# A change to a kernel

A Trainium2 kernel in raw Bass. Each change is traced through the code before it is run; then its result is given, and at the end why.

## The inputs

From the reference program:

~~~python
D_MODEL = 1024
BATCH = 1
SEQ = 256
DEPTH = 1
HEAD_DIM = 64
FOX_HEADS = D_MODEL // 2 // HEAD_DIM
RWKV_HEADS = D_MODEL // 2 // HEAD_DIM
FOX_WIDTH = FOX_HEADS * HEAD_DIM
RWKV_WIDTH = RWKV_HEADS * HEAD_DIM
D_MIX = FOX_WIDTH + RWKV_WIDTH
Q_BLOCK = 128
RMS_EPS = 1e-6
LNX_EPS = 64e-5
DECAY_LORA = max(32, int(round(1.8 * D_MODEL ** 0.5 / 32)) * 32)
ICLR_LORA = max(32, int(round(1.8 * D_MODEL ** 0.5 / 32)) * 32)
GATE_LORA = max(32, int(round(0.6 * D_MODEL ** 0.8 / 32)) * 32)
FOX_SPLITS = [FOX_WIDTH, FOX_WIDTH, FOX_WIDTH, FOX_WIDTH, FOX_HEADS, FOX_HEADS, FOX_HEADS]
RWKV_SPLITS = [RWKV_WIDTH, RWKV_WIDTH, RWKV_WIDTH, DECAY_LORA, ICLR_LORA, GATE_LORA]
FOX_COLS = sum(FOX_SPLITS)
RWKV_COLS = sum(RWKV_SPLITS)
D_IN_PROJ = FOX_COLS + RWKV_COLS
FORGET_BIAS_MEAN = 3.0
N_EXPERTS = 64
N_GROUPS = 8
TOPK_GROUPS = 4
TOP_K = 6
D_EXPERT = 256
D_SHARED = 256
ROUTED_SCALE = 2.5
EXPERT_BLOCK = 256
GROUP_HEADS = 4
N_GROUPS_2 = 4
N_IN = sum(IN_SIZES)
def setup_inputs(seed=0):
    out = dict(first_inputs(seed))
    for name, value in second_inputs(seed + 1).items():
        if name != "x":
            out[name + "_2"] = value
    return out
def setup_inputs(seed=0):
    import zlib
    import numpy as np
    out = dict(_drawn_inputs(seed))
    spreads = {}
    factors = {'fox_qn_g': 3.002,
     'fox_kn_g': 3.23,
     'rw_decay_up': 12.095,
     'mlstm_norm_2': 3.22,
     'hgrn_norm_2': 3.206,
     'ffn_conv_b_2': 8.0,
     'fox_on_g': 3.223,
     'rw_lnx_g': 3.026,
     'rw_lnx_b': 5.112}
    for name, (base, spread) in spreads.items():
        noise = np.random.default_rng([zlib.crc32(name.encode()), seed]).standard_normal(out[name].shape)
        drawn = base * np.exp(spread * noise) if base else spread * noise
        out[name] = jnp.asarray(drawn.astype(out[name].dtype))
    for name, factor in factors.items():
        out[name] = (out[name] * factor).astype(out[name].dtype)
    return out
~~~

## The kernel

This version passes the check below. Parts that the changes do not touch are left out, as marked.

~~~python
import math
from contextlib import ExitStack
import concourse.bass as bass
import numpy as np
from concourse import mybir
F32 = mybir.dt.float32
I32 = mybir.dt.int32
F32R = mybir.dt.float32r
ALU = mybir.AluOpType
ACT = mybir.ActivationFunctionType
AX = mybir.AxisListType
P = 128
T = 2
D = 1024
KT = D // P
BANK = 512
# ... lines 17 to 109 left out
def build(nc, A, consts, out):
# ... lines 111 to 114 left out
    ctx = ExitStack()
    def sb(name, shape, stack=ctx):
        return stack.enter_context(nc.sbuf_tensor(name, shape, F32))
    def stack_i32(stack, name, shape):
        return stack.enter_context(nc.sbuf_tensor(name, shape, I32))
    def stack_r(stack, name, shape):
        return stack.enter_context(nc.sbuf_tensor(name, shape, F32R))
    def sem(name):
        return ctx.enter_context(nc.semaphore(name))
    with ctx:
        RING = 2
        def with_low(name, shape, stack=ctx, low_shape=None):
            with ExitStack() as first:
                whole = sb(name, shape, first)
            return whole, stack_r(stack, name + "_12", low_shape or shape)
        ring, w_low = with_low("ring", [P, RING, KT * BANK + BANK])
# ... lines 131 to 136 left out
        ones = sb("ones", [1, P])
# ... lines 138 to 149 left out
        ada_sums = ring[:, 0, 0:4 * D]
        late_slot = (ring[:, 1, 0:2 * D], ring[:, 1, 2 * D:4 * D])
        h_scale, h_shift, norm1_cols = small[:, 24:32], small[:, 32:40], small[:, 40:48]
        rw_stack = ExitStack()
# ... lines 154 to 160 left out
        side_stack = ExitStack()
        with ExitStack() as ada:
            ada_ring = sb("ada_ring", [P, ADA_RING, 4 * BANK], ada)
        AUG = HD + 2
        with ExitStack() as before_heads:
# ... lines 166 to 177 left out
        wkv_stack = ExitStack()
# ... lines 179 to 189 left out
        with ExitStack() as in_heads:
# ... lines 191 to 203 left out
        p2_stack = ExitStack()
# ... lines 205 to 211 left out
        par_stack = ExitStack()
        with ExitStack() as shared:
# ... lines 214 to 221 left out
        moe_stack = ExitStack()
# ... lines 223 to 239 left out
        router_w = in_spare(P, KT, EXPERTS)
        router_b = in_spare(P, EXPERTS)
        score = in_spare(P, T, EXPERTS)
        sel = in_spare(P, T, EXPERTS)
        rt = in_spare(P, 6, T, EXPERTS)
        wts = in_spare(P, T, EXPERTS)
        assert taken[0] <= 2 * D
        taken[0] = 4 * D
        maskT = in_spare(EXPERTS, T * P)
        rankT = in_spare(EXPERTS, T * P)
        wtsT = in_spare(EXPERTS, T * P)
        of_chunk = in_spare(EXPERTS, 2, NC)
        assert taken[0] <= 6 * D
        rc = sb("rc", [P, 16], moe_stack)
        place = sb("place", [P, T, NC], moe_stack)
        weight = sb("weight", [P, T, NC], moe_stack)
        expert_of = stack_i32(moe_stack, "expert_of", [1, NC])
        tail_i = stack_i32(moe_stack, "tail_i", [1, 1])
        def gate_up_of(a, k):
            return a.rearrange("p (g k n) -> p g k n", g=2, k=KT)[:, :, k, :]
        def by_row(a, n):
            return a.rearrange("p (j k) -> p j k", k=n)
        def by_chunk(a, n):
            return a.rearrange("p (k j) -> p j k", k=n)
        xn_high = gains2_12[:, 2:4, :]
        hg_first = spare[:, 4 * D:4 * D + 12 * P].rearrange("p (k s c) -> p k s c", k=KT // 2, s=3)
        hg_last = xT[:, 0:KT // 2, :].rearrange("p k (s c) -> p k s c", s=2)
        y_high = mod_12[:, SC, :]
        y_low = xT_low[:, KT // 2:KT, :].rearrange("p k c -> p (k c)")
        pick = mod_12[:, SH, 0:BANK].rearrange("p (t c) -> p t c", t=T)
        putT = mod_12[:, SH, BANK:D].rearrange("p (b t c) -> p b t c", b=2, t=T)
        slot_w = rc[:, 10:12]
        silu_g = silu_c[:, 4:8, :].rearrange("p (t b) c -> p t (b c)", t=T)
        act_e = tmp[:, 0:BANK].rearrange("p (t c) -> p t c", t=T)
        act_eT = tmp[:, BANK:D].rearrange("p (t k c) -> p t k c", t=T, k=D_E // P)
        put = silu_c[:, 0:4, :].rearrange("p (b t) c -> p b t c", b=2)
        moe_stack.close()
# ... lines 277 to 282 stand in the diff
        e_row = sb("e_row", [GH, 2, T * P], mix_stack)
        qT2 = sb("qT2", [P, 2, T * P], mix_stack)
        kT2 = sb("kT2", [P, 2, T * P], mix_stack)
        v_aug = sb("v_aug", [P, T, GH, HD + 1], mix_stack)
        sc2 = sb("sc2", [P, 2, 3 * P], mix_stack)
        pr2 = sb("pr2", [P, 2, 3 * P], mix_stack)
        wT2 = sb("wT2", [P, 2, 3 * P], mix_stack)
        hg = sb("hg", [P, 5, T, GW], mix_stack)
        LF, HQ, HK, QK, HS = range(5)
        ex2 = sb("ex2", [P, 2, T * GW], mix_stack)
        fT = sb("fT", [P, 2, T * P], mix_stack)
        at = mod[:, SH, :].rearrange("p (a i c) -> p a i c", a=2, i=4)
        atx = mod[:, SC, 0:BANK].rearrange("p (a i c) -> p a i c", a=2, i=2)
        mem = (silu_c[:, :, :].rearrange("p k c -> p (k c)"), mod[:, GT, :])
        ckT = silu_c[:, :, :].rearrange("p (h b) c -> p h (b c)", h=CH)
        cv = mod[:, GT, :].rearrange("p (t c) -> p t c", t=T)
        mix_stack.close()
        end_stack = ExitStack()
        hbuf = sb("hbuf", [P, T, D], end_stack)
        cqT = sb("cqT", [P, CH, T * P], end_stack)
        scx = sb("scx", [P, 2, T, 2 * P], end_stack)
        prx = sb("prx", [P, 2, T, 2 * P], end_stack)
        prxT = sb("prxT", [P, 2, 4 * P], end_stack)
        cs = sb("cs", [P, 6, T * CH], end_stack)
        end_stack.close()
        par_stack.close()
        ffn_stack = ExitStack()
        hbuf_f = xn
        gateT = sb("gateT", [P, 2, 2, 2 + T * P], ffn_stack)
        convT = silu_c[:, :, :].rearrange("p (b i c) x -> p b i (c x)", b=2, i=2)
        siluT = mod[:, GT, :].rearrange("p (b i c) -> p b i c", b=2, i=2)
        actT, act_low = with_low("actT", [P, FT_TILES, T * P], ffn_stack)
        w_high = stack_r(ffn_stack, "w_high", [P, RING, KT * BANK])
        act_high = stack_r(ffn_stack, "act_high", [P, FT_TILES, T * P])
        xT_high = mod_12[:, 0:2, :].rearrange("p a (k c) -> p (a k) c", c=T * P)
        ffn_stack.close()
        p2_stack.close()
        bank = [ctx.enter_context(nc.psum_tensor(f"bank{i}", [P, BANK], F32)) for i in range(8)]
        w_full = [sem(f"w_full{i}") for i in range(RING)]
        lin_mm = sem("lin_mm")
# ... lines 323 to 356 left out
        vec_chain = sem("vec_chain")
# ... lines 358 to 447 left out
        in_high_made = sem("in_high_made")
# ... lines 449 to 460 left out
        def job(kind, w, lo, n, kt=KT, bias=None):
            dst = lambda slot: ring[:, slot, 0:kt * n].rearrange("p (k n) -> p k n", k=kt)
            parts = [(dst, A[w].rearrange("(k p) n -> p k n", p=P)[:, :, lo:lo + n])]
            if bias is not None:
                parts.append((lambda slot: ring[0:1, slot, KT * BANK:KT * BANK + n],
# ... lines 466 to 476 left out
        IN2_SLOT = len(jobs) + 1
        job("in2", "w_in_2", N_IN2 * BANK, IN2 - N_IN2 * BANK, bias="b_in_2")
        for w in ("w_ck_2", "w_cv_2"):
            job("cross", w, 0, CW)
        for h in range(2):
            job("mix", "w_mix_out_2", h * BANK, BANK)
        job("cross", "w_cq_2", 0, CW)
        job("co", "w_co_2", 0, D, kt=CW // P)
        J_OUT = len(IN_JOBS)
        N_OUT = dict(co=4)
        ROW_OF = (gate1, mod[:, SH, :], mod[:, SC, :], mod[:, GT, :])
        N_ROWS = 2 * len(ROW_OF)
        outputs = {}
        for j, (kind, *_rest) in enumerate(jobs):
            for t in range(N_OUT.get(kind, T)):
                outputs[(j, t)] = len(outputs)
            if j == J_OUT - 1:
                for i in range(N_ROWS):
                    outputs[(("row", i), 0)] = len(outputs)
            if kind == "in2":
                for i in range(N_IN2):
                    for t in range(T):
                        outputs[(("in2", i), t)] = len(outputs)
        for i in range(FF_JOBS):
            outputs[(len(jobs) + i, 0)] = len(outputs)
        J_IN2 = J_OUT + 2
        N_LATE = 4
        N_P2 = len(GAINS) - N_LATE - 2 + len(ROWS) + 3 + 2 + 1 + len(CONST_2)
        J_CK, J_CV, J_MIX = (J_IN2 + 1 + i for i in range(3))
        J_CQ, J_CO = J_MIX + 2, J_MIX + 3
        J_FFN = J_CO + 1
        assert J_FFN == len(jobs)
        UNIT = KT * 256
        units = []
        for i in range(FF_JOBS):
            for part in range(2):
                lo = part * D_FF + i * 256
                units.append((KT, A["w_ffn_in_2"].rearrange("(k p) n -> p k n", p=P)[:, :, lo:lo + 256]))
        for i in range(0, FT_TILES, 2):
# ... lines 516 to 521 stand in the diff
        def of_unit(a, u, lo=0, n=UNIT):
            lo += u % 2 * UNIT
            return a[:, (J_FFN + u // 2) % RING, lo:lo + n]
        def lin_bank(o):
            return o % 2 + 2 * (o in [outputs[(J_OUT + 1, t)] for t in range(T)]
                                or o in [outputs[(("row", i), 0)] for i in range(N_ROWS)])
        def after(j, t=0):
            return outputs[(j, t)] + 1
        def last_of(j):
            return after(j, N_OUT.get(jobs[j][0], T) - 1)
        TP_H = 0
        TP_AUG = 5
        TP_LORA = TP_AUG + 8
        TP_PROB = TP_LORA + 2
        TP_TIL = TP_PROB + HEADS
        TP_Y = TP_TIL + 8
        SC_CUMF = 0
        SC_FOX = (1, 2, 3, 4, 8, 12, 13, 15)
        SC_LORA = (5, 9)
        SC_CUM = (14, 16, 17)
        SC_GRAM = 18
        SC_ROUTER = SC_GRAM + 21
        SC_ROUTE = SC_ROUTER + 1
        SC_G2 = SC_ROUTE + 4
        SC_ML = SC_G2 + 1
        SC_MOBA = SC_ML + 2 * GH
        SC_HG = SC_MOBA + GH
        SC_X = SC_HG + 3 * (LEVELS + 1)
        TP_H2 = TP_Y + 4
        TP_IN2 = TP_H2 + 4
        TP_MEM = TP_IN2 + 4
        TP_ML = TP_MEM + 4
        TP_MOBA = TP_ML + 4
        TP_P2 = TP_MOBA + 2
        TP_HG = TP_P2 + GH
        TP_Y2 = TP_HG + LEVELS + 1
        TP_XN = TP_Y2 + 4
# ... lines 559 to 568 left out
        def _(sp):
            def stream(first, last):
                for j in range(first, last):
                    if j >= RING:
                        if J_IN2 < j <= J_IN2 + RING:
                            sp.wait_ge(lin_mm, after(("in2", N_IN2 - 1), T - 1))
                        else:
                            sp.wait_ge(lin_mm, last_of(j - RING))
                    for dst, src in jobs[j][4]:
                        sp.dma_start(dst(j % RING), src).then_inc(w_full[j % RING], 16)
# ... lines 579 to 606 left out
            def experts_of_pair(parity, e, gu_free, dn_free):
                gu_free()
                for c in range(2):
                    gate_up(ring[:, c, 0:GU_W] if parity == 0 else gu_odd[:, c, :],
# ... lines 611 to 632 left out
            for u in range(2 * N_IN2):
# ... lines 634 to 642 left out
                sp.dma_start(of_half(ring, u).rearrange("p (k n) -> p k n", n=BANK),
                             w[:, u % 2 * KT // 2:(u % 2 + 1) * KT // 2, c]).then_inc(full, 16)
                if u % 2:
                    sp.dma_start(ring[0:1, (IN2_SLOT + u // 2) % RING, KT * BANK:KT * BANK + BANK],
                                 A["b_in_2"][c].rearrange("(a n) -> a n", a=1)).then_inc(full, 16)
            stream(J_IN2 + 1, len(jobs))
            for u, (k, src) in enumerate(units):
# ... lines 650 to 657 left out
                sp.dma_start(of_unit(ring, u).rearrange("p (k n) -> p k n", k=k), src).then_inc(unit_full[u % 4], 16)
# ... lines 659 to 662 left out
        def _(act):
            chain = [0]
            def link(ins):
                chain[0] += 1
                ins.then_inc(act_chain, 1)
                act.wait_ge(act_chain, chain[0])
# ... lines 669 to 681 left out
            def lin_copy(j, t, dst):
                act.wait_ge(lin_mm, after(j, t))
                act.activation(dst, bank[lin_bank(outputs[(j, t)])][:, 0:jobs[j][2]], ACT.Copy).then_inc(lin_evac, 1)
            def lin_copy_heads(j, i, dst):
                act.wait_ge(lin_mm, after(j, i))
                act.activation(dst[:, 2 * i:2 * i + 2, :],
                               bank[outputs[(j, i)] % 2][:, :].rearrange("p (h c) -> p h c", h=2), ACT.Copy)\
# ... lines 689 to 702 left out
            for j in range(RING):
# ... lines 704 to 774 left out
            def scale_late(n):
                for u in range(late_n[0], late_n[0] + n):
                    act.wait_ge(ada_full[1 + u % 2], 16 * (u // 2 + 2))
                    act.activation(late_slot[u % 2], late_slot[u % 2], ACT.Copy,
# ... lines 779 to 808 left out
            for t in range(T):
                if t:
                    for i in range(N_ROWS):
                        act.wait_ge(lin_mm, after(("row", i)))
                        act.activation(ROW_OF[i // 2][:, i % 2 * BANK:(i % 2 + 1) * BANK],
                                       bank[lin_bank(outputs[(("row", i), 0)])][:, :], ACT.Copy).then_inc(lin_evac, 1)
                act.wait_ge(u_mm, 3 * t + 1)
                act.activation(rhs_u[:, 0, :], bank[2][:, :], ACT.Copy).then_inc(u_evac, 1)
                act.wait_ge(u_mm, 3 * t + 2)
                act.activation(rhs_u[:, 1, :], bank[3][:, :], ACT.Copy).then_inc(u_evac, 1)
                act.wait_ge(u_mm, 3 * t + 3)
                act.activation(y_rw[:, t, :], bank[2][:, :], ACT.Copy).then_inc(u_evac, 1)
# ... lines 821 to 830 left out
            for t in range(T):
                act.activation(xn_high[:, t, :], xn[:, t, :], ACT.Copy).then_inc(xn_high_made, 1)
# ... lines 833 to 840 left out
            for t in range(T):
                act.wait_ge(actT_mm, t + 1)
                act.activation(act_eT[:, t, :, :], bank[6 + t][:, 0:D_E].rearrange("p (k c) -> p k c", c=P),
                               ACT.Copy).then_inc(actT_copied, 1)
            def gathered(step, dst):
                for h in range(2):
                    act.wait_ge(gather_mm, step * 2 + h + 1)
                    act.activation(dst[:, 2 * h:2 * h + 2, :, :],
                                   bank[6 + h][:, :].rearrange("p (k s c) -> p k s c", k=2, s=2), ACT.Copy)\
                        .then_inc(gather_copied, 1)
            def move_odd():
                act.activation(hg_first[:, :, 1, :], hg_first[:, :, 2, :], ACT.Copy).then_inc(odd_moved, 1)
# ... lines 853 to 859 left out
            with act.Fori(0, QUADS) as i:
                for parity in range(2):
# ... lines 862 to 871 left out
                    act.activation(act_eT[:, 0, :, :], bank[5][:, 0:D_E].rearrange("p (k c) -> p k c", c=P),
                                   ACT.Copy).then_inc(actT_copied, 1)
                    act.wait_ge(spread_mm, p + 3)
                    for h in range(2):
                        act.wait_ge(down_mm, p * 2 + 1 + h)
                        act.activation(y_high[:, h * BANK:(h + 1) * BANK], bank[6 + h][:, :], ACT.Copy)\
                            .then_inc(y_copied, 1)
            with act.Fori(0, tail) as j:
                act.wait_ge(gu_mm, j * 2 + (PAIRS + 4))
                act.activation(silu_g[:, 0, :], bank[4][:, 0:D_E], ACT.Silu).then_inc(gate_act, 1)
                for h, dst in enumerate((hg_first, hg_last)):
                    act.wait_ge(gather_mm, j * 2 + (2 * PAIRS + 5 + h))
                    act.activation(dst[:, :, 0, :], bank[6 + h][:, :].rearrange("p (k c) -> p k c", c=P), ACT.Copy)\
                        .then_inc(gather_copied, 1)
                act.wait_ge(actT_mm, j + (PAIRS + 3))
                act.activation(act_eT[:, 0, :, :], bank[5][:, 0:D_E].rearrange("p (k c) -> p k c", c=P),
                               ACT.Copy).then_inc(actT_copied, 1)
                act.wait_ge(spread_mm, j + (PAIRS + 3))
                for h in range(2):
                    act.wait_ge(down_mm, j * 2 + (2 * PAIRS + 1 + h))
                    act.activation(y_high[:, h * BANK:(h + 1) * BANK], bank[6 + h][:, :], ACT.Copy)\
                        .then_inc(y_copied, 1)
            act.sem_inc(experts_copied, 1)
            for i, name in enumerate(GAINS):
                if 2 <= i < len(GAINS) - N_LATE:
                    act.dma_start(gain_of(i), bcast(A[name])).then_inc(p2_loaded, 16)
            for i, name in enumerate(ROWS):
                act.dma_start(rows2[:, i, :], bcast(A[name])).then_inc(p2_loaded, 16)
            for i in range(3):
                act.dma_start(rows2[:, 3 + i, :], bcast(A["sconv_w_2"][i])).then_inc(p2_loaded, 16)
            act.dma_start(conv_w[:, :, :], A["ffn_conv_w_2"]).then_inc(p2_loaded, 16)
            act.dma_start(conv_b[:, :], A["ffn_conv_b_2"]).then_inc(p2_loaded, 16)
            act.wait_ge(rel_made, 1)
            act.dma_start(rel[0:BUCKETS, :], A["rel_bias_2"]).then_inc(p2_loaded, 16)
            for name in CONST_2:
                act.dma_start(cst[name][:, :], consts[name]).then_inc(p2_loaded, 16)
            squares([x[:, 1, :]], [xn[:, 1, :]])
            rstd(small[:, 18:20], small[:, 16:18])
            act.wait_ge(x2_ready, 1)
            for t in range(T):
                act.dma_start(mem[t], A["mem_2"][t * P:(t + 1) * P, :]).then_inc(mem_loaded, 16)
            for i in range(len(GAINS) - N_LATE, len(GAINS)):
                act.dma_start(gain_of(i), bcast(A[GAINS[i]])).then_inc(late_gains, 16)
            squares([x[:, 1, :]], [xn[:, 1, :]])
# ... lines 916 to 921 stand in the diff
            act.wait_ge(tp_evac, TP_IN2 + 4)
# ... lines 923 to 928 stand in the diff
                if i < N_IN2 - 1:
                    in_high(2 * i + 2)
                    in_high(2 * i + 3)
                if i == 0:
                    rstd(small[:, 18:20], small[:, 16:18])
                for t in range(T):
                    act.wait_ge(lin_mm, after(("in2", i), t))
                    act.activation(z2[:, t, i * BANK:(i + 1) * BANK], bank[lin_bank(outputs[(("in2", i), t)])][:, :],
                                   ACT.Copy).then_inc(lin_evac, 1)
                if i == M_F // BANK:
                    act.wait_ge(lin_evac, after(("in2", i), 1))
                    f = ms[:, 0, :].rearrange("p (t h) -> p t h", t=T)
                    link(act.activation(f, z2[:, :, M_F:M_F + GH], ACT.Abs))
                    link(act.activation(ms[:, 1, :], ms[:, 0, :], ACT.Exp, scale=-1.0))
                    act.activation(ms[:, 2, :], ms[:, 1, :], ACT.Ln, bias=1.0).then_inc(ml_ln, 1)
            act.wait_ge(hankel_made, 1)
            for h in range(GH):
                row = rel_row[h:h + 1, :]
                act.dma_start(hankel[:, h, :], bass.AP(row.tensor, row.offset, [list(row.ap[0]), [1, P], [1, 2 * P]]))\
                    .then_inc(rel_copied, 16)
            act.wait_ge(lin_evac, after(("in2", N_IN2 - 1), 1))
            act.activation(z2[:, :, M_O:M_O + GW], z2[:, :, M_O:M_O + GW], ACT.Sigmoid).then_inc(z2_act, 1)
            act.activation(hg[:, LF, :, :], z2[:, :, H_F:H_F + GW], ACT.Sigmoid)
            act.activation(hg[:, HQ, :, :], z2[:, :, H_Q:H_Q + GW], ACT.Silu)
            act.activation(z2[:, :, H_G:H_G + GW], z2[:, :, H_G:H_G + GW], ACT.Silu).then_inc(hg_act, 1)
            act.wait_ge(m_ready, 1)
            act.activation(ms[:, 8, :], ms[:, 7, :], ACT.Exp, scale=-1.0).then_inc(m_exp, 1)
            for h in range(GH):
                act.wait_ge(d_ready, h + 1)
                if h >= 2:
                    act.wait_ge(w_ready, h - 1)
                act.activation(pr2[:, h % 2, 0:2 * P], sc2[:, h % 2, 0:2 * P], ACT.Exp, bias=ms[:, 5, h:h + 1])
                act.activation(pr2[:, h % 2, 2 * P:3 * P], sc2[:, h % 2, 2 * P:3 * P], ACT.Exp,
                               bias=ms[:, 5, GH + h:GH + h + 1]).then_inc(w_exp, 1)
            act.wait_ge(den_ready, 1)
            act.activation(ms[:, 10, :], ms[:, 9, :], ACT.Abs).then_inc(m_exp, 1)
            for h in range(GH):
# ... lines 966 to 1012 left out
            for i in range(4):
                act.wait_ge(lin_mm, after(J_CO, i))
                act.activation(hbuf[:, i // 2, (i % 2) * BANK:(i % 2 + 1) * BANK],
                               bank[outputs[(J_CO, i)] % 2][:, :], ACT.Copy).then_inc(lin_evac, 1)
# ... lines 1017 to 1027 left out
            def split_high(u):
                act.wait_ge(unit_full[u % 4], 16 * (u // 4 + 1))
                for q in range(0, UNIT, PIECE):
                    act.activation(of_unit(w_high, u, q, PIECE), of_unit(ring, u, q, PIECE), ACT.Copy)\
                        .then_inc(high_made, 1)
            def act_split_high(i):
                act.wait_ge(act_ready, i + 1)
                act.activation(act_high[:, 2 * i:2 * i + 2, :], actT[:, 2 * i:2 * i + 2, :], ACT.Copy)\
# ... lines 1036 to 1038 left out
            act.activation(xT_high, xT[:, :, :], ACT.Copy).then_inc(x_high_made, 1)
            split_high(1)
            for i in range(FF_JOBS):
# ... lines 1042 to 1044 left out
                act.activation(gateT[:, i % 2, :, 2:2 + T * P],
                               bank[outputs[(J_FFN + i, 0)] % 2][:, :].rearrange("p (i c) -> p i c", i=2),
                               ACT.Copy).then_inc(lin_evac, 1)
# ... lines 1048 to 1058 left out
            for t in range(T):
                act.wait_ge(ffn_mm, 2 * t + 2)
                for h in range(2):
                    ins = act.activation(hbuf_f[:, t, h * BANK:(h + 1) * BANK], bank[2 + 2 * t + h][:, :], ACT.Copy)
# ... lines 1063 to 1067 left out
        def _(pe):
            full = [0] * RING
# ... lines 1070 to 1072 left out
            def dense_tile(j, t, lhs, tiles=T, bias=False, part=(0, 1), bank_free=False):
                kind, lo, n, kt, parts, _ = jobs[j]
                if t == 0 and part[0] == 0:
                    full[j % RING] += 16 * len(parts)
                    pe.wait_ge(w_full[j % RING], full[j % RING])
# ... lines 1078 to 1080 left out
                for k in range(kt * part[0] // part[1], kt * (part[0] + 1) // part[1]):
                    mm = pe.matmul(bank[lin_bank(o)][:, 0:n], lhs(k, t), ring[:, j % RING, k * n:(k + 1) * n],
# ... lines 1083 to 1085 left out
                if bias:
                    mm = pe.matmul(bank[lin_bank(o)][:, 0:n], ones[0:1, :],
                                   ring[0:1, j % RING, KT * BANK:KT * BANK + n], start=False, stop=True)
# ... lines 1089 to 1092 left out
            def product(out, w, x, start, stop):
                pe.matmul(out, w[0], x[0], start=start, stop=False, skip_group_check=True)
                pe.matmul(out, w[0], x[1], start=False, stop=False, skip_group_check=True)
                return pe.matmul(out, w[1], x[0], start=False, stop=stop, skip_group_check=True)
# ... lines 1097 to 1218 left out
            for t in range(T):
# ... lines 1220 to 1274 left out
                def with_state(b, i):
                    if t == 0:
                        return
                    for pair in range(4):
                        pe.matmul(b[:, pair * P:(pair + 1) * P], tilT[:, pair, i, :], stateT[:, pair, :],
                                  start=(pair == 0), stop=False, skip_group_check=True)
# ... lines 1281 to 1286 left out
                for h in range(HEADS):
                    c = slice(h * HD, (h + 1) * HD)
                    mm = pe.matmul(bank[2][:, c], gram[:, slot(h), 2, :], V(h), start=(t == 0), stop=True,
                                   skip_group_check=True)
# ... lines 1291 to 1298 left out
                for h in range(HEADS):
                    c = slice(h * HD, (h + 1) * HD)
                    pe.matmul(bank[2][:, c], gram[:, slot(h), 1, :], rhs_u[:, 1, c], start=(t == 0), stop=False,
                              skip_group_check=True)
                    mm = pe.matmul(bank[2][:, c], gram[:, slot(h), 3, :], V(h), start=False, stop=True,
                                   skip_group_check=True)
# ... lines 1305 to 1374 left out
            for t in range(T):
                pe.wait_ge(actT_copied, t + 1)
                for h in range(2):
                    for k in range(D_E // P):
                        lo = k * D + h * BANK
                        mm = pe.matmul(bank[2 * t + h][:, :], act_eT[:, t, k, :], sh_dn[:, lo:lo + BANK],
                                       start=(k == 0), stop=False, skip_group_check=True)
# ... lines 1382 to 1398 left out
            def spread(p, prev, last=False):
                pe.wait_ge(y_split, p * 2 + 4)
                pe.wait_ge(put_copied, p + 1)
                for t in range(T):
                    for h in range(2):
                        pe.matmul(bank[2 * t + h][:, :], putT[:, prev, t, :],
                                  y_high[:, h * BANK:(h + 1) * BANK], start=False, stop=False, skip_group_check=True)
                        mm = pe.matmul(bank[2 * t + h][:, :], putT[:, prev, t, :], y_low[:, h * BANK:(h + 1) * BANK],
                                       start=False, stop=last, skip_group_check=True)
# ... lines 1408 to 1435 left out
            with pe.Fori(0, QUADS) as i:
                for parity in range(2):
# ... lines 1438 to 1442 left out
                    gate_up_products((lambda c: ring[:, c, 0:GU_W]) if parity == 0 else (lambda c: gu_odd[:, c, :]), parity)\
# ... lines 1444 to 1459 left out
            with pe.Fori(0, tail) as j:
# ... lines 1461 to 1464 left out
                gate_up_products(lambda c: ring[:, c, 0:GU_W], 0).then_inc(gu_mm, 2)
                pe.wait_ge(pick_ready, j * 2 + (2 * QUADS + 6))
                pe.wait_ge(y_split, p * 2 + 4)
                for k in range(KT):
                    out_k = bank[6 + k // 4][:, k % 4 * P:(k % 4 + 1) * P]
                    for t in range(T):
                        pe.matmul(out_k, xn_high[:, t, k * P:(k + 1) * P], pick[:, t, 0:P], start=(t == 0), stop=False)
                        mm = pe.matmul(out_k, xn_low[:, t, k * P:(k + 1) * P], pick[:, t, 0:P], start=False,
                                       stop=(t == T - 1))
                    if k % 4 == 3:
                        mm.then_inc(gather_mm, 1)
                pe.wait_ge(put_copied, p + 1)
                pe.wait_ge(act_made, p + 3)
                act_transposes()
                spread(p, 1).then_inc(spread_mm, 1)
                pe.wait_ge(dn_full[0], j * 32 + (QUADS + 1) * 32)
                pe.wait_ge(actT_copied, p + 3)
                for h in range(2):
                    pe.wait_ge(gather_copied, j * 2 + (2 * PAIRS + 5 + h))
                    down_products(h, 0)
                pe.wait_ge(put_ready, p * 4 + 12)
                put_transpose(p + 1, 0)
            spread(tail + PAIRS, 1, last=True).then_inc(experts_added, 1)
            pe.wait_ge(experts_copied, 1)
            transpose_all(xn, layer=3)
            pe.wait_ge(tp_evac, TP_IN2 + 4)
            dense(J_IN2, xTk, bias=True)
            pe.wait_ge(x_low_made, 1)
            for u in range(2 * N_IN2):
                for t in range(T):
                    o = outputs[(("in2", u // 2), t)]
                    b = bank[lin_bank(o)]
                    if u % 2 == 0:
                        pe.wait_ge(lin_evac, o - 1)
                    for i in range(KT // 2):
                        k = u % 2 * KT // 2 + i
                        if t == 0 and i * BANK % PIECE == 0:
                            pe.wait_ge(in_low_made, u * PIECES + i * BANK // PIECE + 1)
# ... lines 1503 to 1510 stand in the diff
                    mm.then_inc(in_done, 1)
            def dense_T_quarter(j, i, quarter):
                h, first = quarter // 2, quarter % 2 * KT // 2
                o = outputs[(j, i)]
                if quarter == 0:
                    if i == 0:
                        full[j % RING] += 16 * len(jobs[j][4])
                        pe.wait_ge(w_full[j % RING], full[j % RING])
                    pe.wait_ge(lin_evac, o - 1)
                for k in range(first, first + KT // 2):
                    lo = k * CW + (2 * i + h) * CHD
                    mm = pe.matmul(bank[o % 2][:, h * 2 * P:(h + 1) * 2 * P], ring[:, j % RING, lo:lo + CHD],
                                   xT[:, k, :], start=(k == 0), stop=(k == KT - 1))
                if quarter == 3:
                    mm.then_inc(lin_mm, 1)
            def keys_values_part(n):
                i, quarter = n // 4, n % 4
                if i < 2:
                    dense_T_quarter(J_CK, i, quarter)
                else:
                    dense_tile(J_CV, i - 2, xTk, part=(quarter, 4))
            pe.wait_ge(p2_loaded, 16 * N_P2)
            pe.matmul(bank[2][0:GH, 0:3 * P], rel[:, :], cst["bucket"][:, :], start=True, stop=True).then_inc(rel_mm, 1)
            pe.wait_ge(ml_logf, 1)
            b = score_bank()
            pe.matmul(b[:, 0:GH], cst["triu"][:, :], ms[:, 3, 0:GH], start=True, stop=True)
            pe.matmul(b[:, GH:2 * GH], cst["triu"][:, :], ms[:, 3, GH:2 * GH], start=True, stop=False)
            pe.matmul(b[:, GH:2 * GH], ones_pp[:, :], ms[:, 3, 0:GH], start=False, stop=True).then_inc(sc_mm, 1)
            transpose_all(mem, layer=4)
            pe.wait_ge(e_ready, 1)
            transposes([(t * P, (t + 1) * P, GH, ms[:, 5, t * GH:(t + 1) * GH]) for t in range(T)])
            def pair_transposes(lo):
                transposes([((2 * pair + t) * P, (2 * pair + t + 1) * P, P, z2[:, t, lo + pair * P:lo + (pair + 1) * P])
                            for pair in range(2) for t in range(T)])
            pair_transposes(M_Q)
            pair_transposes(M_K)
            pe.wait_ge(m_row, 1)
# ... lines 1548 to 1678 left out
            full[J_CO % RING] += 16
            pe.wait_ge(w_full[J_CO % RING], full[J_CO % RING])
            for t in range(T):
                for h in range(2):
                    o = outputs[(J_CO, 2 * t + h)]
                    pe.wait_ge(lin_evac, o - 1)
                    for k in range(CW // P):
                        lo = k * D + h * BANK
                        mm = pe.matmul(bank[o % 2][:, :], xTk(k, t), ring[:, J_CO % RING, lo:lo + BANK],
# ... lines 1688 to 1692 left out
            for i in range(FF_JOBS):
                o = outputs[(J_FFN + i, 0)]
                pe.wait_ge(lin_evac, o - 1)
                for part in range(2):
# ... lines 1697 to 1700 left out
                    for half in range(2):
                        for k in range(KT):
                            if half == 0 and k * 256 % PIECE == 0:
                                pe.wait_ge(low_made, u * PIECES + k * 256 // PIECE + 1)
                            mm = product(b[:, half * 2 * P:(half + 1) * 2 * P],
                                         [of_unit(w, u, k * 256 + half * P, P) for w in (w_high, w_low)],
                                         (xT_high[:, k, :], xT_low[:, k, :]), k == 0, k == KT - 1)
                    mm.then_inc(up_mm if part else lin_mm, 1)
            for i in range(0, FT_TILES, 2):
                u = 2 * FF_JOBS + i // 2
                pe.wait_ge(act_low_made, i // 2 + 1)
                for t in range(T):
                    for h in range(2):
                        for k in range(2):
                            if t == h == 0:
                                pe.wait_ge(low_made, u * PIECES + k + 1)
                            mm = product(bank[2 + 2 * t + h][:, :],
                                         [a[:, i + k, t * P:(t + 1) * P] for a in (act_high, act_low)],
                                         [of_unit(w, u, k * D + h * BANK, BANK) for w in (w_high, w_low)],
# ... lines 1720 to 1725 left out
        def _(pool):
            n = [0]
            def link(ins):
                n[0] += 1
                ins.then_inc(pool_chain, 1)
                pool.wait_ge(pool_chain, n[0])
            pool.wait_ge(mu_loaded, 16)
            for i, j in enumerate((J_LORA, J_R, J_KR, J_VR)):
# ... lines 1734 to 1739 left out
                link(pool.tensor_tensor(prev, prev, z, ALU.subtract))
# ... lines 1741 to 1755 left out
            for lo, hi in SHIFT_PARTS:
                pool.dma_start(conv[lo + 1:hi + 1, 1, :, :], conv[lo:hi, 0, :, :]).then_inc(conv_shift, 16)
            pool.dma_start(conv[2:P, 2, :, :], conv[0:P - 2, 0, :, :]).then_inc(conv_shift, 16)
            pool.dma_start(conv[0:1, 1, 1, :], conv[P - 1:P, 0, 0, :]).then_inc(conv_shift, 16)
            pool.dma_start(conv[0:2, 2, 1, :], conv[P - 2:P, 0, 0, :]).then_inc(conv_shift, 16)
        @block.vector
        def _(dve):
            chain = [0]
            def link(ins):
                chain[0] += 1
                ins.then_inc(vec_chain, 1)
                dve.wait_ge(vec_chain, chain[0])
# ... lines 1768 to 1789 left out
            dve.memset(ones[:, :], 1.0).then_inc(ones_ready, 1)
# ... lines 1791 to 1825 left out
            dve.tensor_tensor(fs[:, 5, 0:16], fs[:, 1, 0:16], fs[:, 4, 0:16], ALU.subtract).then_inc(logf_ready, 1)
# ... lines 1827 to 1831 left out
            for t in range(T):
                kv = z_fox[:, t, 512:1536]
                prev = kv_prev[:, t, :]
                link(dve.tensor_tensor(prev, prev, kv, ALU.subtract))
# ... lines 1836 to 1931 left out
            def shifted_decay(t):
                dve.wait_ge(rw_exp, 2 * t + 1)
                link(dve.tensor_tensor(y_rw[:, t, :], bank[6 + SC_CUM[t] % 2][:, :], logw[:, t, :], ALU.subtract))
# ... lines 1935 to 2048 left out
            for t in range(T):
# ... lines 2050 to 2055 left out
                link(dve.tensor_tensor(heads(y), heads(y), per_head(ws[:, 4, 8 * t:8 * t + 8]), ALU.subtract))
# ... lines 2057 to 2143 left out
            for t in range(T):
                dve.wait_ge(xn_high_made, t + 1)
                dve.tensor_tensor(xn_low[:, t, :], xn[:, t, :], xn_high[:, t, :].bitcast(F32), ALU.subtract)\
# ... lines 2147 to 2171 left out
            link(dve.tensor_tensor(rc[0:EXPERTS, 1:2], rc[0:EXPERTS, 2:3], rc[0:EXPERTS, 0:1], ALU.subtract))
# ... lines 2173 to 2178 left out
            link(dve.tensor_scalar(minus, over_no, rc[0:EXPERTS, 1:2], 1.0, ALU.subtract, ALU.add))
# ... lines 2180 to 2229 left out
            def y_remainder(h):
                c = slice(h * BANK, (h + 1) * BANK)
                dve.tensor_tensor(y_low[:, c], bank[6 + h][:, :], y_high[:, c].bitcast(F32), ALU.subtract)\
# ... lines 2233 to 2257 left out
                                      place[:, t, bass.ds(j * 2 + (EXPERTS + 2), 2)].unsqueeze(2).broadcast_to([P, 2, CS]),
                                      ALU.is_equal).then_inc(pick_ready, 1)
                dve.wait_ge(gate_act, p + 3)
                dve.wait_ge(actT_mm, p + 2)
                dve.wait_ge(put_copied, p + 1)
                weighted_act(0)
                make_put(p + 1, 0)
                for h in range(2):
                    dve.wait_ge(y_copied, p * 2 + 5 + h)
                    dve.wait_ge(spread_mm, p + 3)
                    y_remainder(h)
                dve.tensor_copy(putT[:, 1, :, :], putT[:, 0, :, :]).then_inc(put_moved, 1)
                dve.wait_ge(put_moved, j + 1)
                split_put(p + 1, 0)
            dve.wait_ge(experts_added, 1)
            for t in range(T):
                for h in range(2):
                    c = slice(h * BANK, (h + 1) * BANK)
                    link(dve.tensor_tensor(tmp[:, c], bank[2 * t + h][:, :], mod[:, GT, c], ALU.mult))
                link(dve.tensor_tensor(x[:, t, :], x[:, t, :], tmp[:, :], ALU.add))
            dve.sem_inc(x2_ready, 1)
            FINAL, MIX_PRE, MIX_POST, MEM, CROSS_PRE, CROSS_POST, FFN_PRE, FFN_POST = range(8)
            def norm_into(dst, src, g, by_act=1, ready=None):
                rows = lambda a, t: a[t] if isinstance(a, tuple) else a[:, t, :]
                sums_of_squares(lambda t: rows(src, t), by_act)
                rsqrt_mean(small[:, 16:18], small[:, 16:18], D, RMS_EPS)
                for t in range(T):
                    link(dve.scalar_tensor_tensor(rows(dst, t), rows(src, t), small[:, 18 + t:19 + t],
                                                  gain_of(g), ALU.mult, ALU.mult))
                    if ready is not None:
                        dve.sem_inc(ready, 1)
            def add_normed(src, g):
                norm_into(src, src, g, by_act=2)
                for t in range(T):
                    link(dve.tensor_tensor(x[:, t, :], x[:, t, :], src[:, t, :], ALU.add))
            dve.wait_ge(first_gains, 32)
            norm_into(x, x, FINAL)
# ... lines 2295 to 2300 stand in the diff
                    dve.tensor_tensor(at_piece(w_low), at_piece(ring), at_piece(w_high_in).bitcast(F32), ALU.subtract)\
                        .then_inc(in_low_made, 1)
            dve.wait_ge(x_high_made, 1)
            dve.wait_ge(lin_mm, after(J_IN2, 1))
            dve.tensor_tensor(xT_low[:, :, :], xT[:, :, :], xT_high.bitcast(F32), ALU.subtract).then_inc(x_low_made, 1)
            for u in range(4):
                in_low(u)
            dve.wait_ge(p2_loaded, 16 * N_P2)
            dve.wait_ge(mem_loaded, 32)
            norm_into(mem, mem, MEM, by_act=0, ready=xn_ready)
            col = lambda i: ms[:, i, :].rearrange("p (t h) -> p t h", t=T)
            link(dve.memset(conv[:, :, 0, :], 0.0))
            for u in range(4, 2 * N_IN2):
                in_low(u)
                if u == 2 * (M_F // BANK + 2) + 1:
                    dve.wait_ge(ml_ln, 1)
                    link(dve.tensor_scalar(col(3), z2[:, :, M_F:M_F + GH], 0.0, None, ALU.min))
                    link(dve.tensor_tensor(ms[:, 3, :], ms[:, 3, :], ms[:, 2, :], ALU.subtract))
                    dve.sem_inc(ml_logf, 1)
            dve.wait_ge(rel_mm, 1)
            link(dve.tensor_copy(rel_row[:, :], bank[2][0:GH, 0:3 * P]))
            dve.sem_inc(hankel_made, 1)
            dve.wait_ge(sc_mm, SC_G2 + 1)
            link(dve.tensor_copy(ms[:, 4, :], bank[6 + SC_G2 % 2][:, 0:T * GH]))
            dve.sem_inc(sc_evac, 1)
            link(dve.tensor_tensor(col(5), z2[:, :, M_I:M_I + GH], col(4), ALU.subtract))
            dve.sem_inc(e_ready, 1)
            untranspose()
            def next_tp():
                g = tp_n[0]
                tp_n[0] += 1
                dve.wait_ge(tp_mm, g + 1)
                return bank[4 + g % 2]
            def pair_copy(dst):
                dve.tensor_copy(dst[:, :, :], next_tp()[:, :].rearrange("p (i c) -> p i c", i=2)).then_inc(tp_evac, 1)
            link(dve.tensor_copy(e_row[:, 0, :], next_tp()[0:GH, 0:T * P]))
            dve.sem_inc(tp_evac, 1)
            link(dve.tensor_tensor_scan(e_row[:, 1, :], e_row[:, 0, :], e_row[:, 0, :], 0.0, ALU.max, ALU.max))
            dve.sem_inc(m_row, 1)
            pair_copy(qT2)
            pair_copy(kT2)
            dve.wait_ge(lin_evac, after(("in2", (C_H + GW - 1) // BANK), 1))
            link(dve.tensor_tensor(conv[:, 0, :, :], z2[:, :, C_C:C_C + GW], z2[:, :, C_H:C_H + GW], ALU.mult))
            dve.sem_inc(conv_prod, 1)
            link(dve.tensor_copy(ms[:, 6, :], next_tp()[:, 0:T * GH]))
            dve.sem_inc(tp_evac, 1)
            link(dve.tensor_tensor(ms[:, 7, :], ms[:, 6, :], ms[:, 4, :], ALU.add))
            dve.sem_inc(m_ready, 1)
            for t in range(T):
                link(dve.tensor_copy(v_aug[:, t, :, 0:HD], z2[:, t, M_V:M_V + GW].rearrange("p (h d) -> p h d", d=HD)))
            link(dve.memset(v_aug[:, :, :, HD:HD + 1], 1.0))
            for h in range(GH):
                n = SC_ML + 2 * h
                dve.wait_ge(sc_mm, n + 1)
                if h >= 2:
                    dve.wait_ge(w_exp, h - 1)
                a = bank[6 + n % 2]
                dve.tensor_tensor(sc2[:, h % 2, 0:2 * P], a[:, 0:2 * P], cst["causal_t"][:, 0:2 * P], ALU.add)
                link(dve.tensor_tensor(sc2[:, h % 2, 2 * P:3 * P], a[:, P:2 * P], cst["causal_t"][:, 2 * P:3 * P], ALU.add))
                dve.sem_inc(sc_evac, 1)
                dve.sem_inc(d_ready, 1)
                dve.wait_ge(sc_mm, n + 2)
                dve.wait_ge(w_exp, h + 1)
                if h >= 2:
                    dve.wait_ge(o_mm, h - 1)
                link(dve.scalar_tensor_tensor(wT2[:, h % 2, :], bank[6 + (n + 1) % 2][:, 0:3 * P], HD ** -0.5,
                                              pr2[:, h % 2, :], ALU.mult, ALU.mult))
# ... lines 2368 to 2397 left out
            def hgrn_gates():
                lb = rows2[:, 2, :]
                link(dve.tensor_tensor(lb, lb, lb, ALU.subtract))
# ... lines 2401 to 2404 left out
                link(dve.tensor_tensor(lb, tmp[:, 0:GW], tmp[:, 0:GW], ALU.subtract))
# ... lines 2406 to 2413 left out
                link(dve.tensor_tensor(hg[:, QK, :, :], hg[:, HQ, :, :], hg[:, HK, :, :], ALU.subtract))
            def short_conv(t):
                dve.wait_ge(conv_shift, 80)
                taps = [conv[:, i, t, :] for i in range(3)]
# ... lines 2418 to 2550 left out
            def split_low(u):
                for q in range(PIECES):
                    dve.wait_ge(high_made, u * PIECES + q + 1)
                    at_piece = lambda a: of_unit(a, u, q * PIECE, PIECE)
                    dve.tensor_tensor(at_piece(w_low), at_piece(ring), at_piece(w_high).bitcast(F32), ALU.subtract)\
                        .then_inc(low_made, 1)
            def act_split_low(i):
                dve.wait_ge(act_high_made, i + 1)
                c = slice(2 * i, 2 * i + 2)
                dve.tensor_tensor(act_low[:, c, :], actT[:, c, :], act_high[:, c, :].bitcast(F32), ALU.subtract)\
# ... lines 2561 to 2563 left out
            dve.tensor_tensor(xT_low[:, :, :], xT[:, :, :], xT_high.bitcast(F32), ALU.subtract).then_inc(x_low_made, 1)
# ... lines 2565 to 2620 left out
~~~

## The check

Each version is built for the chip and then run in the instruction-level simulator with its race detector on. The run must end, and the outputs must be finite and agree with the reference within bounds. A version can fail by a data race, a semaphore race, a deadlock, NaN or inf, wrong values, a read of memory that it has not written, or a refusal by the build. The simulator fills memory that was never written with NaN and refuses most reads of bytes that still belong to an earlier tile.

## Change 1, to the kernel above

~~~diff
--- before.py
+++ after.py
@@ -277,6 +277,9 @@
         mix_stack = ExitStack()
         z2 = sb("z2", [P, T, IN2], mix_stack)
         ms = sb("ms", [P, 28, T * GH], mix_stack)
+        with ExitStack() as bias_stack:
+            bias_high = stack_r(bias_stack, "bias_high", [1, 2, BANK])
+            ones_high = stack_r(bias_stack, "ones_high", [1, P])
         conv = sb("conv", [P, 3, T, GW], mix_stack)
         with ExitStack() as projection:
             w_high_in = stack_r(projection, "w_high_in", [P, RING, KT * BANK])
@@ -516,6 +519,8 @@
             units.append((2, A["w_ffn_out_2"].rearrange("(k p) n -> p k n", p=P)[:, i:i + 2, :]))
         PIECE = 1024
         PIECES = UNIT // PIECE
+        def bias_row(a, u):
+            return a[0:1, (IN2_SLOT + u // 2) % RING, KT * BANK:KT * BANK + BANK]
         def of_half(a, u, lo=0, n=UNIT):
             lo += u % 2 * UNIT
             return a[:, (IN2_SLOT + u // 2) % RING, lo:lo + n]
@@ -916,6 +921,8 @@
             rstd(small[:, 18:20], small[:, 16:18])
             def in_high(u):
                 act.wait_ge(in_full[u % 4], (u // 4 + 1) * (32 if u % 2 else 16))
+                if u % 2:
+                    act.activation(bias_high[0:1, u // 2 % 2, :], bias_row(ring, u), ACT.Copy)
                 for q in range(0, UNIT, PIECE):
                     act.activation(of_half(w_high_in, u, q, PIECE), of_half(ring, u, q, PIECE), ACT.Copy)\
                         .then_inc(in_high_made, 1)
@@ -923,6 +930,7 @@
             act.activation(xT_high, xT[:, :, :], ACT.Copy).then_inc(x_high_made, 1)
             for t in range(T):
                 lin_copy(J_IN2, t, z2[:, t, N_IN2 * BANK:IN2])
+            act.activation(ones_high[:, :], ones[:, :], ACT.Copy)
             in_high(0)
             in_high(1)
             for i in range(N_IN2):
@@ -1503,8 +1511,9 @@
                         mm = product(b[:, :], [a[:, k, t * P:(t + 1) * P] for a in (xT_high, xT_low)],
                                      [of_half(w, u, i * BANK, BANK) for w in (w_high_in, w_low)], k == 0, False)
                     if u % 2:
-                        mm = pe.matmul(b[:, :], ones[0:1, :],
-                                       ring[0:1, (IN2_SLOT + u // 2) % RING, KT * BANK:KT * BANK + BANK],
+                        pe.matmul(b[:, :], ones_high[0:1, :], bias_high[0:1, u // 2 % 2, :],
+                                  start=False, stop=False, skip_group_check=True)
+                        mm = pe.matmul(b[:, :], ones_high[0:1, :], bias_row(w_low, u),
                                        start=False, stop=True, skip_group_check=True)
                         mm.then_inc(lin_mm, 1)
                 if u % 2 == 0:
@@ -2295,6 +2304,10 @@
             norm_into(xn, x, MIX_PRE, ready=xn_ready)
             untranspose()
             def in_low(u):
+                if u % 2:
+                    dve.wait_ge(in_high_made, u * PIECES + 1)
+                    dve.tensor_tensor(bias_row(w_low, u), bias_row(ring, u),
+                                      bias_high[0:1, u // 2 % 2, :].bitcast(F32), ALU.subtract)
                 for q in range(PIECES):
                     dve.wait_ge(in_high_made, u * PIECES + q + 1)
                     at_piece = lambda a: of_half(a, u, q * PIECE, PIECE)
~~~

### Trace

1. The diff, hunk by hunk.
 - Hunk 1: allocates `bias_high` [1, 2, BANK] and `ones_high` [1, P], both F32R, in `bias_stack`, between `ms` and `conv`.
 - Hunk 2: adds `bias_row(a, u)`, elements KT * BANK to KT * BANK + BANK of partition 0 in slot `(IN2_SLOT + u // 2) % RING`.
 - Hunk 3: for odd `u`, ACT copies the ring's bias row into `bias_high[0:1, u // 2 % 2, :]` before the pieces.
 - Hunk 4: ACT copies `ones` into `ones_high` after the two `lin_copy` calls.
 - Hunk 5: PE's single bias matmul becomes two, `ones_high` with `bias_high` and with `bias_row(w_low, u)`, into the same bank.
 - Hunk 6: for odd `u`, DVE waits on `in_high_made` and writes the bias remainder to `bias_row(w_low, u)`.
 No semaphore is added.

2. Hunk 2 and the bounds of `w_low`. `with_low("ring", [P, RING, KT * BANK + BANK])` gives `w_low` the ring's full shape, because `low_shape` is None. A slot holds 4608 elements, and the row takes 4096 to 4607. It is in bounds. `whole` is entered in `first`, which closes before `stack_r`, so `w_low` takes the bytes of `ring`: the remainder is made in place. The subtraction reads and writes the same elements at the same positions, one by one, as `at_piece(w_low)` does.

3. Hunk 3 against hunk 6: is the bias row split before it is overwritten? PIECE = 1024, UNIT = 8 * 256 = 2048, PIECES = 2. For u = 1, ACT waits for 32, that is both the half and the bias DMA, which increment the same `full`. ACT issues the bias copy and then two piece copies, each incrementing `in_high_made`. DVE waits for 1 * 2 + 1 = 3, the first piece of u = 1. The Trainium skill states that ScalarE's queue is strict FIFO, and that increment sits on the instruction after the bias copy, so the copy precedes it on that queue. For u = 3 the wait is 7 and for u = 5 it is 11, and the order is the same. PE's low read follows `in_low_made` on the pieces that DVE issues after the bias remainder. This closes.

4. Is `bias_high` overwritten by ACT before PE has used it? Slot 0 serves u = 1, 5 and so on; slot 1 serves u = 3, 7. `in_high(2 * i + 2)` and `in_high(2 * i + 3)` run at the head of trip i. Trip 0 makes u = 2 and 3 (slot 1). Trip 1 makes u = 4 and 5 (slot 0), after trip 0's `lin_copy`-like loop waited on `lin_mm` for `("in2", 0)` at t = 0 and t = 1. Those increments are attached to the last bias matmul of u = 1, so both reads of slot 0 are over. The last trip, i = N_IN2 - 1, makes nothing. Against ACT's own rewriting the slot is safe.

5. Operand legality. The F32R pair `ones_high` and `bias_high` has a contraction of one partition, M = 128, N = 512, one bank. `bias_row(w_low, u)` is F32R as well. `bias_high` is read by DVE with `.bitcast(F32)`, in the way `w_high_in` is. All start on partition 0. `start=False` on both, `stop=True` only on the second, continues the group opened at k == 0. No objection arises.

6. Hunk 1's place in memory. The lines are
 `with ExitStack() as bias_stack:` with the two `stack_r` calls in it, and, after the block has ended,
 `conv = sb("conv", [P, 3, T, GW], mix_stack)`.
 Closing a stack gives its bytes back; step 2's `with_low` rests on just that, and `w_high_in` in `projection` is followed by `e_row`, `qT2` and others in the same manner. So `conv` starts at the byte where `bias_high` starts. Question: does `conv` get written while `bias_high` or `ones_high` is live?

7. Offsets in that region, per partition. `bias_high` is 2 * 512 * 4 = 4096 bytes, 0 to 4095, with slot 1 from 2048. `ones_high` is 128 * 4 = 512 bytes, 4096 to 4607. `conv` with GW = GH * HD = 4 * 64 = 256 holds 3 * 2 * 256 * 4 = 6144 bytes; `conv[:, i, t, :]` starts at 2048 * i + 1024 * t. Padding by the allocator would move these by little: `conv` covers the start of both tensors in any case. The greater size of `conv` also means no net growth of space.

8. The first writer of `conv` is DVE: `link(dve.memset(conv[:, :, 0, :], 0.0))`. It stands after `for u in range(4): in_low(u)` and the norm of `mem`, and before `for u in range(4, 2 * N_IN2)`. On partition 0 it zeroes bytes 0 to 1023 (first 256 columns of bias slot 0), 2048 to 3071 (first 256 columns of slot 1), and 4096 to 5119, which contains all of `ones_high`.

9. What orders that memset against PE's reads? PE reads `ones_high` and `bias_high` at u = 1 and u = 3, for t = 0 and 1, after `in_low_made` for those units. DVE raises those counts and goes on. Its next printed waits are `p2_loaded` for 16 * N_P2 and `mem_loaded` for 32, raised by DMAs; then `norm_into(mem, mem, MEM, by_act=0, ...)`, whose helpers are left out but which computes sums on DVE from `mem`. PE's `in_done` and `lin_mm` are not waited on by DVE here; its last `lin_mm` wait is `after(J_IN2, 1)`, before u = 0. So PE's bias matmuls of u = 1 and u = 3 and DVE's memset touch the same bytes with no order. A read on one engine against a write on another.

10. The ACT side. `in_high(5)` writes `bias_high` slot 0 after PE's u = 1, and waits on nothing that DVE raises after the memset; a second unordered pair, write against write, on bytes 0 to 1023.

11. Later trips, supposing the memset happened to fall in a harmless moment. PE at u = 5 and later waits for `in_low_made` of units 4 and up, which DVE makes after the memset. `ones_high` is written only once, before `in_high(0)`, so from then on it is all zeros and the bias of these chunks is lost. On a chip that would be finite and wrong.

12. Further `conv` writers: `link(dve.tensor_tensor(conv[:, 0, :, :], ...))` and pool's shift DMAs come later, behind `lin_evac`, and add nothing that is needed.

13. Weighing. Splitting, slot reuse and matmul forms hold. The fault is the early end of `bias_stack`: `conv` shares the bytes of both new tensors, and its memset falls while they are in use. The missing order between PE's reads at u = 1 and 3 and the DVE memset exists on every schedule, and the detector looks for exactly that; it is met before any output can be compared, so the wrong bias of step 11 comes second. The forecast is a data race.

Verdict before the run: it fails with a data race (chance of passing: 3 in 100).

### Result

The version failed with a data race.

~~~text
RaceCondition: Single-core race (core 0)
WRITE(conv) without proper synchronization with prior op READ(ones_high) which is PE instruction #2791, but this WRITE is only synchronized with PE instructions through #2739.
Prior Instruction I-2897 :  PE Matmult out=[dt.float32@bank1_set:[[512, 128], [1, 512]]] in=[dt.float32r@ring_12_set+4096:[[9216, 1], [1, 512]], dt.float32r@ones_high_set:[[128, 1], [1, 128]]] start_tensor_calc=False stop_tensor_calc=True tile_size=(32, 128) tile_position=(0, 0)  update:S[lin_mm]++1
Current Instruction I-6678 : DVE Memset out=[dt.float32@conv_set:[[1536, 128], [512, 3], [1, 256]]] mode=Const constant=0  update:S[vec_chain]++1
~~~

## Trying a fix

Steps 6 to 9 found this fault. PE #2791 is the bias matmul that reads `ones_high` with the `w_low` row (`ring_12`); `conv`'s memset I-6678 is ordered only through PE #2739. The repair must keep both tensors' bytes clear of `conv`; `projection` already keeps `w_high_in` clear of it.

~~~diff
--- before.py
+++ after.py
@@ -278,10 +278,9 @@
         z2 = sb("z2", [P, T, IN2], mix_stack)
         ms = sb("ms", [P, 28, T * GH], mix_stack)
-        with ExitStack() as bias_stack:
-            bias_high = stack_r(bias_stack, "bias_high", [1, 2, BANK])
-            ones_high = stack_r(bias_stack, "ones_high", [1, P])
         conv = sb("conv", [P, 3, T, GW], mix_stack)
         with ExitStack() as projection:
             w_high_in = stack_r(projection, "w_high_in", [P, RING, KT * BANK])
+            bias_high = stack_r(projection, "bias_high", [1, 2, BANK])
+            ones_high = stack_r(projection, "ones_high", [1, P])
         e_row = sb("e_row", [GH, 2, T * P], mix_stack)
         qT2 = sb("qT2", [P, 2, T * P], mix_stack)
~~~

Both tensors now start after `conv` and `w_high_in`, so the memset misses them. The tensors from `e_row` to `fT` take 33824 bytes against 32768 for `w_high_in`; of these only `fT` reaches `bias_high`, and its writer, left out, likely follows PE's projection products. `projection` needs 37376 bytes, 3552 past the end of `fT`. Whether SBUF has that room rests on left-out allocations, and is the main risk. The split and slot reuse held in the trace. Chance of passing: 76 in 100.

The patched version was refused by the build.

~~~text
AssertionError: ran out of SBUF while allocating tensor bias_high (dt.float32r[1, 2, 512]); need 4096B, have 1760B (base=227584, top=229344)
  line 2630, in kernel: build(nc, A, consts, out)
  line 283, in build: bias_high = stack_r(projection, "bias_high", [1, 2, BANK])
  line 121, in stack_r: return stack.enter_context(nc.sbuf_tensor(name, shape, F32R))
~~~

### A second try, on top of the first

The first try's cause stands, but its patch fell short: the build never reached the simulator. `w_high_in` ends at 227584 and the top is 229344, so 1760 bytes remain where `bias_high` needs 4096. Shared bytes are therefore wanted, with the order supplied instead. `conv` can again cover both tensors if nothing writes it before PE's last bias matmul. The only printed writer that early is the memset between the two `in_low` loops; the product into `conv[:, 0, :, :]` and pool's DMAs follow later. On PE, the `rel` matmul that raises `rel_mm` comes after the whole `2 * N_IN2` loop. Behind `dve.wait_ge(rel_mm, 1)` the memset thus follows every read of `ones_high` and `bias_high`, and the `in_high_made` waits of the second loop put it behind ACT's writes.

~~~diff
--- before.py
+++ after.py
@@ -278,9 +278,10 @@
         z2 = sb("z2", [P, T, IN2], mix_stack)
         ms = sb("ms", [P, 28, T * GH], mix_stack)
+        with ExitStack() as bias_stack:
+            bias_high = stack_r(bias_stack, "bias_high", [1, 2, BANK])
+            ones_high = stack_r(bias_stack, "ones_high", [1, P])
         conv = sb("conv", [P, 3, T, GW], mix_stack)
         with ExitStack() as projection:
             w_high_in = stack_r(projection, "w_high_in", [P, RING, KT * BANK])
-            bias_high = stack_r(projection, "bias_high", [1, 2, BANK])
-            ones_high = stack_r(projection, "ones_high", [1, P])
         e_row = sb("e_row", [GH, 2, T * P], mix_stack)
         qT2 = sb("qT2", [P, 2, T * P], mix_stack)
@@ -2322,5 +2323,4 @@
             norm_into(mem, mem, MEM, by_act=0, ready=xn_ready)
             col = lambda i: ms[:, i, :].rearrange("p (t h) -> p t h", t=T)
-            link(dve.memset(conv[:, :, 0, :], 0.0))
             for u in range(4, 2 * N_IN2):
                 in_low(u)
@@ -2331,4 +2331,5 @@
                     dve.sem_inc(ml_logf, 1)
             dve.wait_ge(rel_mm, 1)
+            link(dve.memset(conv[:, :, 0, :], 0.0))
             link(dve.tensor_copy(rel_row[:, :], bank[2][0:GH, 0:3 * P]))
             dve.sem_inc(hankel_made, 1)
~~~

The layout takes no more space than the version that built. The memset now follows all PE bias reads, and the `conv` product and the shifts still follow the memset, so the zeros of the first rows survive. The wait on `rel_mm` was there already, so no new wait can deadlock. What remains is a left-out use of `conv` or of a `vec_chain` count, and bounds not yet tested on the split bias; all look unlikely to fail. Chance of passing: 90 in 100.

The patched version passed the check.

The run confirms that the moved memset no longer meets a live reader, that the old layout fits and that the outputs stay within bounds; it is not a run on a chip. The patch cures the fault with a wait that was already there and keeps the whole bias split. It gives up the memset's overlap with the projection. The first try's placement was a guess at left-out allocations, as its forecast said, and the build refused it. Its sentence that the repair must keep the bytes of both tensors clear of `conv` was too strict: the patch that passed shares those bytes and orders the write.

## Why change 1 failed

The rule, from the code and the messages: bytes may be reused only when the last reads and writes of the earlier tensor are ordered before the new write. Before the change no live tensor lay under `conv` at its memset. `rel_mm` supplies the order because, as the Trainium skill's TensorE page states, matmuls complete in program order.

A chip would be harmed by the failing version: units from `in_low(4)` on are released after the memset, so their bias is multiplied by zeros (not run).

The trace in hindsight. Steps 6 to 9 decided it, and they hold: the early end of `bias_stack`, the byte ranges, and the missing wait before the memset.

Step 9 leaned on left-out helpers of `norm_into`; the message settles that they order nothing far enough. Step 3 took `full` in the DMA lines to be the `in_full[u % 4]` on which ACT waits; the line that sets `full` is left out.

Step 7's remark that the layout brings no net growth turned out to matter: the first try gave it up, and 1760 bytes were left for the 4096 of `bias_high`.

The zeroed `ones_high` of step 11 and the ACT overlap of step 10 are both gone in the patched version: by `rel_mm` every bias copy and bias matmul is over.

To carry over. When a change gives new tensors a scope that closes before a later tensor is allocated, compute which bytes the later tensor covers and find its first write, even a small memset. Then look for a wait before that write which implies the last read and the last write of the earlier tensors on every engine. If memory is nearly full, moving that first write behind such a wait can be the repair that fits.
